# Ordering of shared PSUM banks around the rotary step and the gated branch merge in a hand-synchronised attention, retention and MoE block

A Trainium2 kernel in raw Bass, reviewed for correctness before it was run.

## The reference

~~~python
import math
import jax
import jax.numpy as jnp
from jax import lax
import numpy as np
D_MODEL = 1024
BATCH = 1
SEQ = 256
DEPTH = 1
NORM_EPS = 1e-5
ATT_HEAD_DIM = 128
ATT_HEADS_PER_GROUP = 4
DILATED_GROUPS = ((128, 1), (512, 4), (2048, 16))
N_ATT_GROUPS = len(DILATED_GROUPS)
N_ATT_HEADS = N_ATT_GROUPS * ATT_HEADS_PER_GROUP
ATT_OUT_WIDTH = ATT_HEADS_PER_GROUP * ATT_HEAD_DIM
REL_BUCKETS = 32
REL_MAX_DIST = 2048
RET_HEADS = 4
RET_DK = 128
RET_DV = 256
RET_CHUNK = 128
ROPE_BASE = 10000.0
PROJ_SPLITS = (
    N_ATT_HEADS * ATT_HEAD_DIM, N_ATT_HEADS * ATT_HEAD_DIM, N_ATT_HEADS * ATT_HEAD_DIM,
    RET_HEADS * RET_DK, RET_HEADS * RET_DK,
    RET_HEADS * RET_DV, RET_HEADS * RET_DV,
    D_MODEL, D_MODEL,
)
PROJ_WIDTH = sum(PROJ_SPLITS)
PROJ_OFFSETS = tuple(int(v) for v in np.cumsum(PROJ_SPLITS)[:-1])
N_EXPERTS = 32
TOP_K = 4
D_EXPERT = 1024
SWIGLU_LIMIT = 7.0
SWIGLU_ALPHA = 1.702
MOE_BLOCK = 256
kernel_name = "hybrid_dilated_retention_moe_block"
def rmsnorm(x, g):
    xf = x.astype(jnp.float32)
    y = xf * lax.rsqrt(jnp.mean(xf * xf, axis=-1, keepdims=True) + NORM_EPS)
    return (y * g.astype(jnp.float32)).astype(x.dtype)
def t5_bucket(dist):
    max_exact = REL_BUCKETS // 2
    d_f = jnp.maximum(dist, 1).astype(jnp.float32)
    large = max_exact + (jnp.log(d_f / max_exact) / math.log(REL_MAX_DIST / max_exact)
                         * (REL_BUCKETS - max_exact)).astype(jnp.int32)
    large = jnp.minimum(large, REL_BUCKETS - 1)
    return jnp.where(dist < max_exact, dist, large)
def dilated_window_attention(q, k, v, rel_bias, dilation, n_steps):
    B, S, H, E = q.shape
    L = S // dilation
    nb = -(-L // n_steps)
    Lp = nb * n_steps
    def to_blocks(t):
        t = t.reshape(B, L, dilation, H, E).transpose(0, 2, 1, 3, 4)
        t = jnp.pad(t, ((0, 0), (0, 0), (0, Lp - L), (0, 0), (0, 0)))
        return t.reshape(B, dilation, nb, n_steps, H, E)
    def with_prev(t):
        prev = jnp.pad(t, ((0, 0), (0, 0), (1, 0), (0, 0), (0, 0), (0, 0)))[:, :, :-1]
        return jnp.concatenate([prev, t], axis=3)
    qb = to_blocks(q)
    kw = with_prev(to_blocks(k))
    vw = with_prev(to_blocks(v))
    qi = jnp.arange(n_steps)[:, None]
    kj = jnp.arange(2 * n_steps)[None, :]
    step_dist = qi + n_steps - kj
    band = (step_dist >= 0) & (step_dist <= n_steps)
    key_step = jnp.arange(nb)[:, None] * n_steps + kj - n_steps
    valid = band[None] & (key_step >= 0)[:, None, :]
    bias = rel_bias[t5_bucket(jnp.maximum(step_dist, 0) * dilation)]
    bias = bias.astype(jnp.float32).transpose(2, 0, 1)
    scale = E ** -0.5
    logits = jnp.einsum('brnqhe,brnkhe->brnhqk', qb, kw).astype(jnp.float32) * scale + bias
    logits = jnp.where(valid[None, None, :, None], logits, -jnp.inf)
    m = jnp.max(logits, axis=-1, keepdims=True)
    p = jnp.exp(logits - m)
    denom = jnp.sum(p, axis=-1)
    o = jnp.einsum('brnhqk,brnkhe->brnqhe', p, vw.astype(jnp.float32))
    o = o / denom.transpose(0, 1, 2, 4, 3)[..., None]
    lse = (m[..., 0] + jnp.log(denom)).transpose(0, 1, 2, 4, 3)
    o = o.reshape(B, dilation, Lp, H, E)[:, :, :L].transpose(0, 2, 1, 3, 4).reshape(B, S, H, E)
    lse = lse.reshape(B, dilation, Lp, H)[:, :, :L].transpose(0, 2, 1, 3).reshape(B, S, H)
    return o, lse
def rotary(t):
    S, E = t.shape[1], t.shape[-1]
    inv = ROPE_BASE ** (-jnp.arange(0, E, 2, dtype=jnp.float32) / E)
    ang = jnp.arange(S, dtype=jnp.float32)[:, None] * inv[None]
    cos = jnp.cos(ang)[None, :, None, :]
    sin = jnp.sin(ang)[None, :, None, :]
    tf = t.astype(jnp.float32)
    t1, t2 = tf[..., 0::2], tf[..., 1::2]
    return jnp.stack([t1 * cos - t2 * sin, t1 * sin + t2 * cos], axis=-1).reshape(t.shape)
def retention_chunkwise(q, k, v):
    B, S, H, dk = q.shape
    dv = v.shape[-1]
    C = RET_CHUNK
    nc = S // C
    log_g = jnp.log(1.0 - 2.0 ** (-5.0 - jnp.arange(H, dtype=jnp.float32)))
    idx = jnp.arange(C, dtype=jnp.float32)
    diff = idx[:, None] - idx[None, :]
    decay = jnp.where(diff >= 0, jnp.exp(jnp.maximum(diff, 0.0)[None] * log_g[:, None, None]), 0.0)
    xi = jnp.exp((idx + 1.0)[:, None] * log_g[None])
    zeta = jnp.exp((C - 1.0 - idx)[:, None] * log_g[None])
    g_chunk = jnp.exp(C * log_g)
    qc = q.reshape(B, nc, C, H, dk)
    kc = k.reshape(B, nc, C, H, dk)
    vc = v.reshape(B, nc, C, H, dv)
    scores = jnp.einsum('bnihd,bnjhd->bnhij', qc, kc) * decay
    inner = jnp.einsum('bnhij,bnjhe->bnihe', scores, vc)
    def step(R, xs):
        q_n, k_n, v_n = xs
        cross = jnp.einsum('bihd,bhde->bihe', q_n, R) * xi[None, :, :, None]
        R = R * g_chunk[None, :, None, None] + jnp.einsum('bjhd,bjhe->bhde', k_n * zeta[None, :, :, None], v_n)
        return R, cross
    R0 = jnp.zeros((B, H, dk, dv), jnp.float32)
    _, cross = lax.scan(step, R0, (qc.transpose(1, 0, 2, 3, 4), kc.transpose(1, 0, 2, 3, 4),
                                   vc.transpose(1, 0, 2, 3, 4)))
    cross = cross.transpose(1, 0, 2, 3, 4)
    return (inner + cross).reshape(B, S, H, dv)
def moe_ffn(h, w_router, b_router, w1, b1, w2, b2):
    B, S, D = h.shape
    T = B * S
    M = MOE_BLOCK
    F = D_EXPERT
    xt = h.reshape(T, D)
    logits = (xt @ w_router + b_router).astype(jnp.float32)
    top_vals, top_idx = lax.top_k(logits, TOP_K)
    gates = jax.nn.softmax(top_vals, axis=-1)
    A = T * TOP_K
    e_flat = top_idx.reshape(A)
    tok_flat = jnp.broadcast_to(jnp.arange(T, dtype=jnp.int32)[:, None], (T, TOP_K)).reshape(A)
    w_flat = gates.reshape(A)
    order = jnp.argsort(e_flat)
    e_sorted = e_flat[order]
    tok_sorted = tok_flat[order]
    w_sorted = w_flat[order]
    counts = jnp.bincount(e_flat, length=N_EXPERTS)
    padded = ((counts + M - 1) // M) * M
    start = jnp.cumsum(counts) - counts
    pend = jnp.cumsum(padded)
    pstart = pend - padded
    pos = pstart[e_sorted] + jnp.arange(A) - start[e_sorted]
    nblk = -(-A // M) + N_EXPERTS
    P = nblk * M
    buf_tok = jnp.full((P,), T, jnp.int32).at[pos].set(tok_sorted)
    buf_w = jnp.zeros((P,), jnp.float32).at[pos].set(w_sorted)
    blk_expert = jnp.minimum(jnp.searchsorted(pend, jnp.arange(nblk) * M, side='right'), N_EXPERTS - 1)
    x_pad = jnp.concatenate([xt, jnp.zeros((1, D), xt.dtype)], axis=0)
    def expert_block(args):
        tok, e = args
        xb = x_pad[tok]
        gu = xb @ w1[e] + b1[e]
        gate = jnp.minimum(gu[:, :F], SWIGLU_LIMIT)
        up = jnp.clip(gu[:, F:], -SWIGLU_LIMIT, SWIGLU_LIMIT)
        act = (up + 1.0) * gate * jax.nn.sigmoid(SWIGLU_ALPHA * gate)
        return act @ w2[e] + b2[e]
    yb = lax.map(expert_block, (buf_tok.reshape(nblk, M), blk_expert))
    y = yb.reshape(P, D) * buf_w[:, None].astype(yb.dtype)
    out = jnp.zeros((T + 1, D), yb.dtype).at[buf_tok].add(y)[:T]
    return out.reshape(B, S, D).astype(h.dtype)
def setup_inputs(seed: int = 0) -> dict:
    key = jax.random.key(seed)
    ks = jax.random.split(key, 16)
    D = D_MODEL
    nrm = jax.random.normal
    ret_w = RET_HEADS * RET_DV
    return {
        "x": nrm(ks[0], (BATCH, SEQ, D), jnp.float32),
        "norm_mix_g": 1.0 + 0.02 * nrm(ks[1], (DEPTH, D), jnp.float32),
        "w_in": nrm(ks[2], (DEPTH, D, PROJ_WIDTH), jnp.float32) * D ** -0.5,
        "rel_bias": 0.5 * nrm(ks[3], (REL_BUCKETS, N_ATT_HEADS), jnp.float32),
        "w_att_branch": nrm(ks[4], (DEPTH, ATT_OUT_WIDTH, D), jnp.float32) * ATT_OUT_WIDTH ** -0.5,
        "w_ret_branch": nrm(ks[5], (DEPTH, ret_w, D), jnp.float32) * ret_w ** -0.5,
        "w_out": nrm(ks[6], (DEPTH, D, D), jnp.float32) * D ** -0.5,
        "norm_ffn_g": 1.0 + 0.02 * nrm(ks[7], (DEPTH, D), jnp.float32),
        "w_router": nrm(ks[8], (DEPTH, D, N_EXPERTS), jnp.float32) * D ** -0.5,
        "b_router": 0.01 * nrm(ks[9], (DEPTH, N_EXPERTS), jnp.float32),
        "w1": nrm(ks[10], (DEPTH, N_EXPERTS, D, 2 * D_EXPERT), jnp.float32) * D ** -0.5,
        "b1": 0.01 * nrm(ks[11], (DEPTH, N_EXPERTS, 2 * D_EXPERT), jnp.float32),
        "w2": nrm(ks[12], (DEPTH, N_EXPERTS, D_EXPERT, D), jnp.float32) * D_EXPERT ** -0.5,
        "b2": 0.01 * nrm(ks[13], (DEPTH, N_EXPERTS, D), jnp.float32),
        "norm_final_g": 1.0 + 0.02 * nrm(ks[14], (D,), jnp.float32),
    }
def reference(x, norm_mix_g, w_in, rel_bias, w_att_branch, w_ret_branch, w_out, norm_ffn_g,
              w_router, b_router, w1, b1, w2, b2, norm_final_g):
    B, S, D = x.shape
    for layer in range(DEPTH):
        h = rmsnorm(x, norm_mix_g[layer])
        proj = h @ w_in[layer]
        q_a, k_a, v_a, q_r, k_r, v_r, g_r, gate_a, gate_r = jnp.split(proj, PROJ_OFFSETS, axis=-1)
        q_a = q_a.reshape(B, S, N_ATT_HEADS, ATT_HEAD_DIM)
        k_a = k_a.reshape(B, S, N_ATT_HEADS, ATT_HEAD_DIM)
        v_a = v_a.reshape(B, S, N_ATT_HEADS, ATT_HEAD_DIM)
        outs, lses = [], []
        for g, (window, dilation) in enumerate(DILATED_GROUPS):
            hs = slice(g * ATT_HEADS_PER_GROUP, (g + 1) * ATT_HEADS_PER_GROUP)
            o_g, lse_g = dilated_window_attention(q_a[:, :, hs], k_a[:, :, hs], v_a[:, :, hs],
                                                  rel_bias[:, hs], dilation, window // dilation)
            outs.append(o_g)
            lses.append(lse_g)
        wts = jax.nn.softmax(jnp.stack(lses, axis=0), axis=0)
        att = jnp.sum(wts[..., None] * jnp.stack(outs, axis=0), axis=0)
        att = att.reshape(B, S, ATT_OUT_WIDTH).astype(x.dtype)
        q_r = rotary(q_r.reshape(B, S, RET_HEADS, RET_DK))
        k_r = rotary(k_r.reshape(B, S, RET_HEADS, RET_DK)) * RET_DK ** -0.5
        v_r = v_r.reshape(B, S, RET_HEADS, RET_DV).astype(jnp.float32)
        ret = retention_chunkwise(q_r, k_r, v_r)
        mu = jnp.mean(ret, axis=-1, keepdims=True)
        var = jnp.mean(jnp.square(ret - mu), axis=-1, keepdims=True)
        ret = (ret - mu) * lax.rsqrt(var + NORM_EPS)
        ret = (jax.nn.silu(g_r.astype(jnp.float32)) * ret.reshape(B, S, RET_HEADS * RET_DV)).astype(x.dtype)
        merged = (jax.nn.sigmoid(gate_a) * (att @ w_att_branch[layer])
                  + jax.nn.sigmoid(gate_r) * (ret @ w_ret_branch[layer]))
        x = x + merged @ w_out[layer]
        hf = rmsnorm(x, norm_ffn_g[layer])
        x = x + moe_ffn(hf, w_router[layer], b_router[layer], w1[layer], b1[layer], w2[layer], b2[layer])
    return rmsnorm(x, norm_final_g)
_drawn_inputs = setup_inputs
def setup_inputs(seed=0):
    import zlib
    import numpy as np
    out = dict(_drawn_inputs(seed))
    spreads = {}
    factors = {'b1': 8.0, 'b2': 8.0, 'norm_final_g': 2.874}
    for name, (base, spread) in spreads.items():
        noise = np.random.default_rng([zlib.crc32(name.encode()), seed]).standard_normal(out[name].shape)
        drawn = base * np.exp(spread * noise) if base else spread * noise
        out[name] = jnp.asarray(drawn.astype(out[name].dtype))
    for name, factor in factors.items():
        out[name] = (out[name] * factor).astype(out[name].dtype)
    return out
~~~

## The kernel before

This version failed with a data race:

~~~text
PsumBankConflict: PSUM bank conflict (core 0): PE WRITE(ps) and the earlier DVE READ(ps) both use PSUM bank 6, partitions 0-31, and nothing orders them: the earlier instruction is DVE instruction #13 and engine PE is only synchronized with DVE instructions through #12. Two engines may not access one 2048-byte PSUM bank within the same 32-partition quadrant at the same time, reads included and whether or not their bytes overlap (here partitions 0-127 on DVE and 0-127 on PE): the bank is one single-ported RAM per partition and the hardware does not arbitrate. On trn2 the NEFF runs to completion and NRT reports TRAINIUM_NC_ERROR_TYPE_PSUM_COLLISION (NRT_EXEC_COMPLETED_WITH_ERR, code 1004), a colliding read can return corrupted data and a colliding Activation or DVE write is mostly dropped; measured for every pairing of a PE write, an Activation read or write and a DVE read or write in one block, clean across quadrants and across banks. Order the two with a semaphore wait, or put them on different banks. (neuron-cc's scheduler fences such pairs, in a pass concourse does not run; Tile serializes the accesses to each PSUM bank.)
Prior Instruction I-1907 : DVE TensorTensor wait:S[rotated_pairs]>=2 out=[dt.float32@w2_ring_set+4096:[[8192, 128], [1, 1024]]] in=[dt.float32@ps_set+3072:[[4096, 128], [1, 1024]], dt.float32@A_QK_set+8576:[[10240, 128], [0, 4], [1, 256]]] op=AluOpType.mult  update:S[rotary_done]++1
[cut]
~~~

Parts that the change does not touch are left out, as marked.

~~~python
from contextlib import ExitStack
import numpy as np
import concourse.bass as bass
from concourse import mybir
ALU = mybir.AluOpType
ACT = mybir.ActivationFunctionType
AX = mybir.AxisListType
F32 = mybir.dt.float32
BF16 = mybir.dt.bfloat16
I32 = mybir.dt.int32
U32 = mybir.dt.uint32
P = 128
D = 1024
T = 256
KC = D // P
TT = T // P
EPS = 1e-5
HALF = 512
SLOTS = 4
GROUPS = 3
N_ATT_HEADS = SLOTS * GROUPS
WINDOWS = ((128, 1), (512, 4), (2048, 16))
ATT_SCALE = 128.0 ** -0.5
REL_BUCKETS, REL_MAX_DIST = 32, 2048
MASKED = -1.0e30
RH = 4
DV = 256
N_EXP = 32
TOP_K = 4
F = 1024
CAP = 64
FQ = F // P
LIMIT = 7.0
ALPHA = 1.702
MAX_EXTRA = 16
GROUP_COLS = [0, 512, 1024, 1536, 2048, 2560, 4608, 5120,
              3072, 3584, 4096, 5632, 6144, 6656, 7168,
              7680, 8192, 8704, 9216]
N_GROUPS = len(GROUP_COLS)
QK_GROUPS = 8
W_BUFS = 4
def host_constants():
# ... lines 43 to 59 left out
    slot = np.tile(np.arange(CAP, dtype=f), (P, 2))
# ... lines 61 to 74 left out
    item = np.tile((P - np.arange(P, dtype=f)), (1, 1))
    e_of = np.tile(np.arange(N_EXP, dtype=f), (P, 1))
    return {"c_early": early, "c_lasting": lasting, "c_decay": decay, "c_onehot": onehot,
            "c_mask": mask, "c_item": item, "c_expert": e_of}
def hybrid_block_kernel(nc, x_in, g_mix, w_in, rel_bias, w_att, w_ret, w_out, g_ffn, w_router, b_router,
                        w1, b1, w2, b2, g_final, c_early, c_lasting, c_decay, c_onehot, c_mask, c_item,
                        c_expert, out):
    with ExitStack() as ctx:
        def sb(name, shape, dt=F32):
            return ctx.enter_context(nc.sbuf_tensor(name, shape, dt))
        def sem(name):
            return ctx.enter_context(nc.semaphore(name))
        ps = ctx.enter_context(nc.psum_tensor("ps", [P, 8, HALF], F32))
# ... lines 88 to 97 left out
        A_QK = sb("A_QK", [P, 8192 + 2048])
        A_W = sb("A_W", [P, 8192])
        A_PT = sb("A_PT", [P, 2304])
# ... lines 101 to 147 left out
        XT = A_W[:, 2048:2560].rearrange("p (k s) -> p k s", k=KC)
# ... lines 149 to 163 left out
        scratch = nc.dram_tensor("bias_scratch", (N_ATT_HEADS, 384), F32, kind="Internal").ap()
# ... lines 165 to 201 left out
        s_proj = sem("projection_done")
        s_proje = sem("projection_stored")
        s_rotm = sem("rotated_pairs")
        s_rotd = sem("rotary_done")
        s_sc = sem("scores_done")
        s_sce = sem("scores_stored")
# ... lines 208 to 354 left out
        def _(act):
# ... lines 356 to 379 left out
            def store_projection(g):
                b = 2 * (g % 2)
                act.wait_ge(s_proj, g + 1)
                if g < 8:
                    act.activation(A_QK[:, g * 1024:(g + 1) * 1024], bank(b, 2), ACT.Copy).then_inc(s_proje, 1)
                elif g < 11:
                    act.activation(vA[:, :, (g - 8) * HALF:(g - 7) * HALF], ps[:, b:b + 2, :], ACT.Copy).then_inc(s_proje, 1)
                elif g < 13:
                    act.activation(vR[:, :, (g - 11) * HALF:(g - 10) * HALF], ps[:, b:b + 2, :], ACT.Copy).then_inc(s_proje, 1)
                elif g < 15:
                    if g == 13:
                        act.wait_ge(s_pt, SLOTS * GROUPS)
                    act.activation(gr[:, :, (g - 13) * HALF:(g - 12) * HALF], ps[:, b:b + 2, :], ACT.Silu).then_inc(s_proje, 1)
                else:
                    to = (gateA, gateR)[(g - 15) // 2][:, 4 * ((g - 15) % 2):4 * ((g - 15) % 2) + 4, :]
                    act.activation(to.rearrange("p c t -> p (c t)"), bank(b, 2), ACT.Sigmoid).then_inc(s_proje, 1)
            def exps(s):
                act.wait_ge(s_max, s + 1)
# ... lines 398 to 429 left out
                if t:
                    act.wait_ge(s_sq, TT + t)
                act.activation(junk, xb[:, t, :], ACT.Square, accum_out=ssq[:, t:t + 1]).then_inc(s_sq, 1)
            act.wait_ge(s_ms, 2)
            act.activation(rstd, rstd, ACT.Sqrt).then_inc(s_root, 1)
            for b in range(4):
                act.wait_ge(s_xt, b + 1)
                act.activation(xnT[:, 2 * b:2 * b + 2, :].rearrange("p c t -> p (c t)"), bank(b), ACT.Copy)\
                    .then_inc(s_xte, 1)
            act.dma_start(b2_sb, b2).then_inc(s_b2, 16)
            for t in range(TT):
                act.wait_ge(s_tk, t + 1)
                act.activation(top[:, t * 64 + 16:t * 64 + 20], top[:, t * 64:t * 64 + 4], ACT.Exp,
                               bias=top[:, t * 64 + 24:t * 64 + 25],
                               accum_out=top[:, t * 64 + 25:t * 64 + 26]).then_inc(s_tke, 1)
            act.wait_ge(s_h, 2 * TT)
            act.dma_start(gain[:, :], bass.AP(g_final.tensor, 0, [[0, P], [1, D]])).then_inc(s_gain, 16)
            act.wait_ge(s_gtp, 1)
            act.activation(gT, ps[0:N_EXP, 6, 0:T], ACT.Copy).then_inc(s_gte, 1)
            def store_x(s, i):
                act.wait_ge(s.gathered, i + 1)
                act.wait_ge(s.w1_used, i * KC)
                act.activation(XT.rearrange("p k s -> p (k s)"), bank(6), ACT.Copy).then_inc(s.x, 1)
            def sigmoid(s, i):
                act.wait_ge(s.g, i + 1)
                act.activation(sg, gl, ACT.Sigmoid, scale=ALPHA).then_inc(s.sig, 1)
            def store_act_low(s, i):
                act.wait_ge(s.at, i * 2 + 1)
                act.activation(actT[:, 0:256], ps[:, 6, 0:256], ACT.Copy).then_inc(s.at_lo, 1)
            store_x(main, 0)
            with act.Fori(0, N_EXP) as i:
                sigmoid(main, i)
                store_x(main, i + 1)
                store_act_low(main, i)
            act.wait_ge(s_table, 1)
            n = act.value_load(list_i[0:1, 0:1], min_val=0, max_val=MAX_EXTRA)
            with act.If(n > 0):
                with act.Fori(0, n) as i:
                    store_x(extra, i)
                    sigmoid(extra, i)
                    store_act_low(extra, i)
            for t in range(TT):
                act.wait_ge(s_x2, TT + t + 1)
                if t:
                    act.wait_ge(s_sq, 2 * TT + t)
                act.activation(junk, xb[:, t, :], ACT.Square, accum_out=ssq[:, t:t + 1]).then_inc(s_sq, 1)
            act.wait_ge(s_ms, 3)
            act.activation(rstd, rstd, ACT.Sqrt).then_inc(s_root, 1)
        @block.tensor
        def _(pe):
            def transposes(src, first_bank, done):
                for c in range(KC):
                    for t in range(TT):
                        o = (c % 2) * T + t * P
                        mm = pe.transpose(ps[:, first_bank + c // 2, o:o + P], src[:, t, c * P:(c + 1) * P], ident)
                    if c % 2:
                        mm.then_inc(done, 1)
            pe.wait_ge(s_last, 16)
            pe.wait_ge(s_biasin, 48)
            pe.matmul(ps[0:N_ATT_HEADS, 7, 0:384], rel_sb, onehot_sb, start=True, stop=True).then_inc(s_tabp, 1)
            pe.wait_ge(s_h, TT)
            transposes(xb, 0, s_ht)
            pe.wait_ge(s_early, 16)
            pe.wait_ge(s_toep, 16)
            for n in range(6):
                if n >= 4:
                    pe.wait_ge(s_flipe, n - 3)
                else:
                    pe.wait_ge(s_tabd, 1)
                pe.matmul(bank(4 + n % 4), flip, toep_up[:, n * HALF:(n + 1) * HALF], start=True, stop=True)\
                    .then_inc(s_flip, 1)
            def project(g):
                w, b = win[g % W_BUFS], 2 * (g % 2)
                pe.wait_ge(s_win[g % W_BUFS], 32 * (g // W_BUFS + 1))
                if g == 0:
                    pe.wait_ge(s_hte, 4)
                elif g >= 2:
                    pe.wait_ge(s_proje, g - 1)
                if g < 8 or g >= 15:
                    for c in range(4):
                        for k in range(KC):
                            mm = pe.matmul(ps[:, b + c // 2, (c % 2) * T:(c % 2 + 1) * T], w[:, k, c * P:(c + 1) * P],
                                           hT[:, k, :], start=(k == 0), stop=(k == KC - 1))
                else:
                    for t in range(TT):
                        for k in range(KC):
                            mm = pe.matmul(bank(b + t), hT[:, k, t * P:(t + 1) * P], w[:, k, :],
                                           start=(k == 0), stop=(k == KC - 1))
                mm.then_inc(s_proj, 1)
            def rotate_pairs():
                pe.wait_ge(s_early, 16)
                pe.wait_ge(s_proje, 8)
                pe.wait_ge(s_flipe, 6)
                for i in range(2):
                    for h in range(RH):
                        mm = pe.matmul(psf[:, 4 * HALF + (4 * i + h) * T:4 * HALF + (4 * i + h + 1) * T], rot,
                                       qk[:, 6 + i, h, :], start=True, stop=True)
                    mm.then_inc(s_rotm, 1)
            def scores(s):
                if s == 0:
                    pe.wait_ge(s_rotd, 2)
                else:
                    pe.wait_ge(s_pte, GROUPS * s)
                for g in range(GROUPS):
                    pe.matmul(psf[:, 4 * HALF + g * T:4 * HALF + (g + 1) * T], qk[:, g, s, P:T], qk[:, 3 + g, s, :],
                              start=True, stop=True)
                for g in range(GROUPS):
                    mm = pe.matmul(ps[:, 6, g * P:(g + 1) * P], qk[:, g, s, 0:P], qk[:, 3 + g, s, 0:P],
                                   start=True, stop=True)
                mm.then_inc(s_sc, 1)
            def transpose_probs(s):
                pe.wait_ge(s_diag, 2 * (s + 1))
                for g in range(GROUPS):
                    for n, (tile, k) in enumerate(((0, 0), (1, 0), (1, 1))):
                        mm = pe.matmul(ps[:, 4 + g, n * P:(n + 1) * P], probs[:, s % 2, g, (tile + k) * P:(tile + k + 1) * P],
                                       diag[:, 2 * s + tile, :], start=True, stop=True)
                    mm.then_inc(s_pt, 1)
            def attend(s):
                pe.wait_ge(s_pte, GROUPS * (s + 1))
                pe.wait_ge(s_proje, 11)
                if s == SLOTS - 1:
                    pe.wait_ge(s_rse, RH)
                elif s:
                    pe.wait_ge(s_pve, s)
                for g in range(GROUPS):
                    c = (g * SLOTS + s) * P
                    pe.matmul(ps[:, 7, 0:T], vA[:, 0, c:c + P], ptb[:, s % 2, g, 0:T],
                              start=(g == 0), stop=False)
                    mm = pe.matmul(ps[:, 7, P:T], vA[:, 1, c:c + P], ptb[:, s % 2, g, T:384],
                                   start=False, stop=(g == GROUPS - 1))
                mm.then_inc(s_pv, 1)
            def ret_scores():
                pe.wait_ge(s_rotd, 4)
                pe.wait_ge(s_pte, GROUPS * SLOTS)
                for h in range(RH):
                    if h == 3:
                        pe.wait_ge(s_pve, 3)
                    pe.matmul(ps[:, 4 + h, 0:T], qk[:, 7, h, 0:P], qk[:, 6, h, :], start=True, stop=True)
                    pe.matmul(ps[:, 4 + h, T:384], qk[:, 7, h, P:T], qk[:, 6, h, P:T], start=True, stop=True)\
                        .then_inc(s_rs, 1)
            def ret_out():
                pe.wait_ge(s_rse, RH)
                pe.wait_ge(s_proje, 13)
                for t in range(TT):
                    if t == 1:
                        pe.wait_ge(s_pve, 4)
                    for h in range(RH):
                        o = psf[:, (4 + 2 * t) * HALF + h * DV:(4 + 2 * t) * HALF + (h + 1) * DV]
                        mm = pe.matmul(o, st[:, h, t * P:(t + 1) * P], vR[:, 0, h * DV:(h + 1) * DV],
                                       start=True, stop=(t == 0))
                        if t == 1:
                            mm = pe.matmul(o, st[:, h, T:384], vR[:, 1, h * DV:(h + 1) * DV], start=False, stop=True)
                    mm.then_inc(s_ro, 1)
            for g in range(9):
                project(g)
            rotate_pairs()
            project(9)
            scores(0)
            for s in range(SLOTS):
                project(10 + s)
                transpose_probs(s)
                if s >= 1:
                    attend(s - 1)
                if s + 1 < SLOTS:
                    scores(s + 1)
            ret_scores()
            project(14)
            attend(SLOTS - 1)
            ret_out()
            project(15)
            project(16)
            pe.wait_ge(s_rg, 2)
            transposes(gr, 4, s_rt)
            project(17)
            project(18)
            pe.wait_ge(s_watt, 16)
            pe.wait_ge(s_pve, SLOTS)
            pe.wait_ge(s_wret, 32)
            pe.wait_ge(s_rte, 4)
            for j in range(4):
                b = 2 * (j % 2)
                if j < 2:
                    pe.wait_ge(s_proje, 18 + j)
                else:
                    pe.wait_ge(s_mg, j - 1)
                for i in range(2):
                    c = 2 * j + i
                    for k in range(4):
                        pe.matmul(ps[:, b, i * T:(i + 1) * T], watt[:, k, c * P:(c + 1) * P], attT[:, k, :],
                                  start=(k == 0), stop=(k == 3))
                for i in range(2):
                    c = 2 * j + i
                    for k in range(KC):
                        mm = pe.matmul(ps[:, b + 1, i * T:(i + 1) * T], wret[:, k, c * P:(c + 1) * P], retT[:, k, :],
                                       start=(k == 0), stop=(k == KC - 1))
                mm.then_inc(s_br, 1)
            pe.wait_ge(s_wouta, 16)
            pe.wait_ge(s_woutb, 16)
            for k in range(KC):
                pe.wait_ge(s_mg, k // 2 + 1)
                for t in range(TT):
                    for half in range(2):
                        mm = pe.matmul(bank(4 + 2 * t + half), mergedT[:, k, t * P:(t + 1) * P],
                                       wout[:, k, half * HALF:(half + 1) * HALF], start=(k == 0), stop=(k == KC - 1))
                    if k == KC - 1:
                        mm.then_inc(s_wo, 1)
            pe.wait_ge(s_h, 2 * TT)
            transposes(xn, 0, s_xt)
            pe.wait_ge(s_small, 64)
            pe.wait_ge(s_xte, 4)
            pe.wait_ge(s_x2, TT)
            for t in range(TT):
                for k in range(KC):
                    mm = pe.matmul(ps[:, 4, t * N_EXP:(t + 1) * N_EXP], xnT[:, k, t * P:(t + 1) * P], wr_sb[:, k, :],
                                   start=(k == 0), stop=(k == KC - 1))
            mm.then_inc(s_lg, 1)
            pe.wait_ge(s_bf, 2)
            pe.wait_ge(s_mask, TT)
            pe.matmul(ps[:, 5, 0:32], before_bf[:, :], mask_bf[:, 0, :], start=True, stop=True)
            pe.matmul(ps[:, 5, 32:64], before_bf[:, :], mask_bf[:, 1, :], start=True, stop=False)
            pe.matmul(ps[:, 5, 32:64], ones_bf[:, :], mask_bf[:, 0, :], start=False, stop=True)
            pe.matmul(ps[:, 5, 64:96], ones_bf[:, :], mask_bf[:, 0, :], start=True, stop=False)
            pe.matmul(ps[:, 5, 64:96], ones_bf[:, :], mask_bf[:, 1, :], start=False, stop=True).then_inc(s_pos, 1)
            for t in range(TT):
                mm = pe.transpose(ps[0:N_EXP, 6, t * P:(t + 1) * P], gates[:, t, 0:N_EXP], ident)
            mm.then_inc(s_gtp, 1)
            pe.wait_ge(s_gte, 1)
            pe.wait_ge(s_b2, 16)
            for t in range(TT):
                for half in range(2):
                    mm = pe.matmul(bank(2 * t + half), gT[:, t * P:(t + 1) * P], b2_sb[:, half * HALF:(half + 1) * HALF],
                                   start=True, stop=True)
            mm.then_inc(s_bias2, 1)
            def gather(s, i):
                pe.wait_ge(s.slots, i + 1)
                for k in range(KC):
                    for part in range(3):
                        for t in range(TT):
                            mm = pe.matmul(ps[:, 6, k * CAP:(k + 1) * CAP], xs[:, part, t, k * P:(k + 1) * P],
                                           s_one[:, t, :], start=(part == 0 and t == 0), stop=(part == 2 and t == 1))
                mm.then_inc(s.gathered, 1)
            def hidden(s, i):
                pe.wait_ge(s.b1, i * 16 + 16)
                pe.wait_ge(s.x, i + 1)
                pe.wait_ge(s.act, i)
                for c in range(4):
                    o = ps[CAP * (c % 2):CAP * (c % 2) + CAP, 4 + c // 2, :]
                    mm = pe.matmul(o, first_row, b1_row[:, c * HALF:(c + 1) * HALF], start=True, stop=False)
                mm.then_inc(s.b1_used, 1)
                for k in range(KC):
                    pe.wait_ge(s.w1[k], i * 16 + 16)
                    for c in range(4):
                        o = ps[CAP * (c % 2):CAP * (c % 2) + CAP, 4 + c // 2, :]
                        mm = pe.matmul(o, XT[:, k, :], w1_ring[:, k, c * HALF:(c + 1) * HALF],
                                       start=False, stop=(k == KC - 1))
                    mm.then_inc(s.w1_used, 1)
            def transpose_act(s, i):
                pe.wait_ge(s.act, i + 1)
                for j in range(4):
                    if j == 2:
                        pe.wait_ge(s.ye, i)
                    mm = pe.transpose(ps[:, 6 + j // 2, (j % 2) * P:(j % 2 + 1) * P], act_sb[:, j * P:(j + 1) * P], ident)
                    if j % 2:
                        mm.then_inc(s.at, 1)
            def project_down(s, i):
                pe.wait_ge(s.at_lo, i + 1)
                pe.wait_ge(s.at_hi, i + 1)
                for n, q in enumerate((0, 1, 2, 3, 4, 5, 6, 7)):
                    if q % 2 == 0:
                        pe.wait_ge(s.w2[q // 2], i * 16 + 16)
                    for c in range(2):
                        lhs = actT[:, (q % 4) * P + (q // 4) * CAP:(q % 4) * P + (q // 4) * CAP + CAP]
                        mm = pe.matmul(ps[CAP * c:CAP * c + CAP, 7, :], lhs, w2_ring[:, q, c * HALF:(c + 1) * HALF],
                                       start=(n == 0), stop=(n == FQ - 1))
                    if q % 2:
                        mm.then_inc(s.w2_used, 1)
            def transpose_slots(s, i):
                pe.wait_ge(s.wslots, i + 1)
                pe.wait_ge(s.at_lo, i + 1)
                for t in range(TT):
                    mm = pe.transpose(ps[:, 6, t * P:(t + 1) * P], s_w[:, t, :], ident)
# ... lines 711 to 738 left out
                    project_down(extra, i)
                    transpose_slots(extra, i)
                    scatter(extra, i + 1)
        @block.vector
        def _(dve):
            chain = [0]
            def link(ins):
                chain[0] += 1
                ins.then_inc(s_dve, 1)
                dve.wait_ge(s_dve, chain[0])
            def root_mean_square(n):
                dve.wait_ge(s_sq, n * TT)
                dve.tensor_scalar(rstd, ssq, 1.0 / D, EPS, ALU.mult, ALU.add).then_inc(s_ms, 1)
                dve.wait_ge(s_root, n)
                link(dve.reciprocal(rstd, rstd))
            dve.wait_ge(s_tabp, 1)
            dve.tensor_tensor(tab_sb, ps[0:N_ATT_HEADS, 7, 0:384], mask_sb, ALU.add).then_inc(s_tabd, 1)
            root_mean_square(1)
            dve.wait_ge(s_gain, 16)
            for t in range(TT):
                dve.scalar_tensor_tensor(xb[:, t, :], xb[:, t, :], rstd[:, t:t + 1], gain[:, :],
                                         ALU.mult, ALU.mult).then_inc(s_h, 1)
            for b in range(4):
                dve.wait_ge(s_ht, b + 1)
                dve.tensor_copy(hT[:, 2 * b:2 * b + 2, :].rearrange("p c t -> p (c t)"), bank(b)).then_inc(s_hte, 1)
            cos4 = cosT.rearrange("p (a t) -> p a t", a=1).broadcast_to([P, 4, T])
            sin4 = sinT.rearrange("p (a t) -> p a t", a=1).broadcast_to([P, 4, T])
            rt4 = rtmp.rearrange("p (a t) -> p a t", a=4)
            for i in range(2):
                dve.wait_ge(s_rotm, i + 1)
                dve.tensor_tensor(rt4, bank(4 + 2 * i, 2).rearrange("p (a t) -> p a t", a=4), sin4, ALU.mult)\
                    .then_inc(s_rotd, 1)
                link(dve.tensor_tensor(qk[:, 6 + i, :, :], qk[:, 6 + i, :, :], cos4, ALU.mult))
                dve.wait_ge(s_rotd, 2 * i + 1)
                dve.tensor_tensor(qk[:, 6 + i, :, :], qk[:, 6 + i, :, :], rt4, ALU.add).then_inc(s_rotd, 1)
                dve.wait_ge(s_rotd, 2 * i + 2)
            dve.wait_ge(s_flipe, 6)
            def store_scores(s):
                dve.wait_ge(s_sc, s + 1)
                if s >= 2:
                    dve.wait_ge(s_pt, GROUPS * (s - 1))
                p3 = psf[:, 4 * HALF:4 * HALF + GROUPS * T].rearrange("p (g k) -> p g k", g=GROUPS)
                p2 = ps[:, 6, 0:GROUPS * P].rearrange("p (g k) -> p g k", g=GROUPS)
                heads = toep[:, s:N_ATT_HEADS:SLOTS, :]
                b = s % 2
                dve.scalar_tensor_tensor(probs[:, b, :, P:384], p3, ATT_SCALE, heads, ALU.mult, ALU.add)
                link(dve.scalar_tensor_tensor(probs[:, b, :, 0:P], p2, ATT_SCALE, heads[:, :, P:T], ALU.mult, ALU.add))
                dve.tensor_reduce(maxes[:, 2 * s:2 * s + 1], probs[:, b, :, 0:P], AX.XY, ALU.max)
                link(dve.tensor_reduce(maxes[:, 2 * s + 1:2 * s + 2], probs[:, b, :, P:384], AX.XY, ALU.max))
                dve.tensor_scalar(negmax[:, 2 * s:2 * s + 2], maxes[:, 2 * s:2 * s + 2], -1.0, None, ALU.mult)\
                    .then_inc(s_max, 1)
            def softmax_scales(s):
                dve.wait_ge(s_exp, 2 * s + 2)
                link(dve.reciprocal(rden[:, 2 * s:2 * s + 2], denom[:, 2 * s:2 * s + 2]))
                for t in range(TT):
                    dve.tensor_scalar(diag[:, 2 * s + t, :], ident, rden[:, 2 * s + t:2 * s + t + 1], None, ALU.mult)\
                        .then_inc(s_diag, 1)
            def store_att(s):
                dve.wait_ge(s_pv, s + 1)
                dve.tensor_copy(attT[:, s, :], ps[:, 7, 0:T]).then_inc(s_pve, 1)
            dve.wait_ge(s_last, 16)
            for s in range(SLOTS):
                if s >= 2:
                    store_att(s - 2)
                store_scores(s)
                softmax_scales(s)
            store_att(2)
            dve.wait_ge(s_decay, 16)
            for h in range(RH):
                dve.wait_ge(s_rs, h + 1)
                dve.tensor_tensor(st[:, h, 0:T], ps[:, 4 + h, 0:T], decay[:, h, :], ALU.mult)
                dve.tensor_tensor(st[:, h, T:384], ps[:, 4 + h, T:384], decay[:, h, 0:P], ALU.mult).then_inc(s_rse, 1)
            store_att(3)
            def ret_head(t, h):
                return psf[:, (4 + 2 * t) * HALF + h * DV:(4 + 2 * t) * HALF + (h + 1) * DV]
            for t in range(TT):
                dve.wait_ge(s_ro, t + 1)
                for h in range(RH):
                    last = dve.bn_stats(bns[:, 4 * t + h, :], ret_head(t, h))
            link(last)
            for n in range(8):
                last = dve.bn_aggr(mv[:, n, :], bns[:, n, :])
            link(last)
            dve.tensor_scalar(rrstd, mv[:, :, 1], EPS, None, ALU.add).then_inc(s_rv, 1)
            dve.wait_ge(s_rr, 1)
            link(dve.reciprocal(rrstd, rrstd))
            dve.wait_ge(s_proje, 15)
            for t in range(TT):
                for h in range(RH):
                    n = 4 * t + h
                    last = dve.tensor_scalar(gr[:, t, h * DV:(h + 1) * DV], gr[:, t, h * DV:(h + 1) * DV],
                                             rrstd[:, n:n + 1], None, ALU.mult)
                link(last)
                for h in range(RH):
                    n = 4 * t + h
                    last = dve.scalar_tensor_tensor(gr[:, t, h * DV:(h + 1) * DV], ret_head(t, h), mv[:, n, 0:1],
                                                    gr[:, t, h * DV:(h + 1) * DV], ALU.subtract, ALU.mult)
                last.then_inc(s_rg, 1)
            for j in range(4):
                dve.wait_ge(s_br, j + 1)
                if j == 0:
                    dve.wait_ge(s_proje, 19)
                b = 2 * (j % 2)
                mg = mergedT[:, 2 * j:2 * j + 2, :].rearrange("p c t -> p (c t)")
                ga = gateA[:, 2 * j:2 * j + 2, :].rearrange("p c t -> p (c t)")
                gg = gateR[:, 2 * j:2 * j + 2, :].rearrange("p c t -> p (c t)")
                dve.tensor_tensor(mg, bank(b), ga, ALU.mult)
                link(dve.tensor_tensor(gg, bank(b + 1), gg, ALU.mult))
                dve.tensor_tensor(mg, mg, gg, ALU.add).then_inc(s_mg, 1)
            for t in range(TT):
                dve.wait_ge(s_x[t], 32)
                dve.wait_ge(s_wo, t + 1)
                dve.tensor_tensor(xb[:, t, :], xb[:, t, :], bank(4 + 2 * t, 2), ALU.add).then_inc(s_x2, 1)
            root_mean_square(2)
            dve.wait_ge(s_gain, 32)
            for t in range(TT):
                dve.scalar_tensor_tensor(xn[:, t, :], xb[:, t, :], rstd[:, t:t + 1], gain[:, :],
                                         ALU.mult, ALU.mult).then_inc(s_h, 1)
            dve.wait_ge(s_h, 2 * TT)
            rest = A_W[:, 0:2048]
            xn_f = xn.rearrange("p t d -> p (t d)")
            part = [xs[:, n, :, :].rearrange("p t d -> p (t d)") for n in range(3)]
            rest = A_W[:, 2048:4096]
            link(dve.tensor_copy(part[0], xn_f))
            link(dve.tensor_tensor(rest, xn_f, part[0], ALU.subtract))
            link(dve.tensor_copy(part[1], rest))
            link(dve.tensor_tensor(rest, rest, part[1], ALU.subtract))
            link(dve.tensor_copy(part[2], rest))
            dve.wait_ge(s_small, 64)
            dve.wait_ge(s_lg, 1)
            lg = [top[:, t * 64 + 32:t * 64 + 64] for t in range(TT)]
            for t in range(TT):
                last = dve.tensor_tensor(lg[t], ps[:, 4, t * N_EXP:(t + 1) * N_EXP], br_sb[:, :], ALU.add)
            link(last)
            for t in range(TT):
                last = dve.max(top[:, t * 64:t * 64 + 8], lg[t])
            link(last)
            for t in range(TT):
                dve.tensor_scalar(top[:, t * 64 + 24:t * 64 + 25], top[:, t * 64:t * 64 + 1], -1.0, None, ALU.mult)\
                    .then_inc(s_tk, 1)
                last = dve.max_index(top[:, t * 64 + 8:t * 64 + 16].bitcast(U32), top[:, t * 64:t * 64 + 8], lg[t])
            link(last)
            chosen = A_W[:, 4096:4096 + 2 * TT * TOP_K * N_EXP].rearrange("p (m t j e) -> p m t j e", m=2, t=TT, j=TOP_K)
            for t in range(TT):
                last = dve.tensor_copy(top[:, t * 64 + 20:t * 64 + 24], top[:, t * 64 + 8:t * 64 + 12].bitcast(U32))
            link(last)
            dve.wait_ge(s_tke, TT)
            for t in range(TT):
                last = dve.reciprocal(top[:, t * 64 + 26:t * 64 + 27], top[:, t * 64 + 25:t * 64 + 26])
            link(last)
            for t in range(TT):
                last = dve.tensor_scalar(top[:, t * 64 + 16:t * 64 + 20], top[:, t * 64 + 16:t * 64 + 20],
                                         top[:, t * 64 + 26:t * 64 + 27], None, ALU.mult)
            link(last)
            for t in range(TT):
                for j in range(TOP_K):
                    idx = top[:, t * 64 + 20 + j:t * 64 + 21 + j]
                    dve.tensor_scalar(chosen[:, 0, t, j, :], expert_sb[:, :], idx, None, ALU.is_equal)
                    last = dve.tensor_scalar(chosen[:, 1, t, j, :], expert_sb[:, :], idx,
                                             top[:, t * 64 + 16 + j:t * 64 + 17 + j], ALU.is_equal, ALU.mult)
            link(last)
            for t in range(TT):
                dve.tensor_reduce(gates[:, t, 0:N_EXP], chosen[:, 1, t, :, :].rearrange("p j e -> p e j"), AX.X, ALU.add)
                last = dve.tensor_reduce(mask_f[:, t, :], chosen[:, 0, t, :, :].rearrange("p j e -> p e j"), AX.X, ALU.add)
            link(last)
            for t in range(TT):
                dve.tensor_copy(mask_bf[:, t, :], mask_f[:, t, :]).then_inc(s_mask, 1)
            for b in range(1, 4):
                dve.tensor_copy(gates[:, :, b * N_EXP:(b + 1) * N_EXP], gates[:, :, 0:N_EXP])
            dve.wait_ge(s_pos, 1)
            for t in range(TT):
                last = dve.scalar_tensor_tensor(posm[:, t, 0:N_EXP], ps[:, 5, t * 32:(t + 1) * 32], 1.0, mask_f[:, t, :],
                                                ALU.add, ALU.mult)
            link(last)
            for b in (3, 2, 1):
                dve.tensor_scalar(posm[:, :, b * N_EXP:(b + 1) * N_EXP], posm[:, :, 0:N_EXP], -1.0 - b * CAP, None, ALU.add)
            link(dve.tensor_scalar(lists[0:1, 96:128], ps[0:1, 5, 64:96], 0.0, None, ALU.add))
            link(dve.tensor_scalar(posm[:, :, 0:N_EXP], posm[:, :, 0:N_EXP], -1.0, None, ALU.add))
            keys = top[0:1, 0:128]
            for b in range(4):
                last = dve.tensor_scalar(keys[:, b * N_EXP:(b + 1) * N_EXP], lists[0:1, 96:128],
                                         float(b * CAP) if b else 1.0e9, None, ALU.is_gt)
            link(last)
            link(dve.tensor_reduce(lists[0:1, 64:65], keys, AX.X, ALU.add))
            link(dve.tensor_copy(list_i[0:1, 0:1], lists[0:1, 64:65]))
            link(dve.tensor_tensor(keys, keys, item_sb[:, :], ALU.mult))
            link(dve.max(lists[0:1, 64:72], keys))
            link(dve.match_replace(keys, lists[0:1, 64:72], keys, 0.0))
            link(dve.max(lists[0:1, 72:80], keys))
            link(dve.tensor_scalar(lists[0:1, 64:80], lists[0:1, 64:80], -1.0, float(P), ALU.mult, ALU.add))
            link(dve.tensor_scalar(lists[0:1, 64:80], lists[0:1, 64:80], float(P - 1), None, ALU.min))
            dve.tensor_copy(list_i[0:1, 16:32], lists[0:1, 64:80])
            for b in range(1, 4):
                last = dve.tensor_scalar(lists[0:1, 80:96] if b == 1 else lists[0:1, 96 + 16 * (b - 2):112 + 16 * (b - 2)],
                                         lists[0:1, 64:80], float(b * N_EXP), -float(N_EXP), ALU.is_ge, ALU.mult)
            link(last)
            for b in range(3):
                link(dve.tensor_tensor(lists[0:1, 64:80], lists[0:1, 64:80], lists[0:1, 80 + 16 * b:96 + 16 * b], ALU.add))
            dve.tensor_copy(list_i[0:1, 32:48], lists[0:1, 64:80]).then_inc(s_table, 1)
            dve.wait_ge(s_table, 1)
            dve.wait_ge(s_zero, 1)
            def slots(s, i, col):
                dve.wait_ge(s.gathered, i)
# ... lines 942 to 999 left out
_INS = ["x", "norm_mix_g", "w_in", "rel_bias", "w_att_branch", "w_ret_branch", "w_out", "norm_ffn_g",
        "w_router", "b_router", "w1", "b1", "w2", "b2", "norm_final_g"]
def kernel(**inputs):
# ... lines 1003 to 1008 left out
    def declare(name, a):
        arrays[name] = a
        args.append(nc.dram_tensor(name, a.shape, _mybir.dt.from_np(a.dtype), kind="ExternalInput").ap())
# ... lines 1012 to 1018 left out
    args.append(nc.dram_tensor("out_0", (T, D), F32, kind="ExternalOutput").ap())
# ... lines 1020 to 1023 left out
~~~

## The change

The change removes PSUM bank conflicts between the tensor engine and its readers. The first attention scores now wait until the second rotary product has been read out of PSUM. The branch projections swap their two bank pairs, so that the first trip uses the pair freed by projection 17 and the second uses the pair freed by projection 18. The vector engine's merge uses the same pairs and waits only for the gate projections that each trip needs.

~~~diff
--- before.py
+++ after.py
@@ -526,9 +526,9 @@
                                        qk[:, 6 + i, h, :], start=True, stop=True)
                     mm.then_inc(s_rotm, 1)
             def scores(s):
                 if s == 0:
-                    pe.wait_ge(s_rotd, 2)
+                    pe.wait_ge(s_rotd, 3)
                 else:
                     pe.wait_ge(s_pte, GROUPS * s)
                 for g in range(GROUPS):
                     pe.matmul(psf[:, 4 * HALF + g * T:4 * HALF + (g + 1) * T], qk[:, g, s, P:T], qk[:, 3 + g, s, :],
@@ -606,9 +606,9 @@
             pe.wait_ge(s_pve, SLOTS)
             pe.wait_ge(s_wret, 32)
             pe.wait_ge(s_rte, 4)
             for j in range(4):
-                b = 2 * (j % 2)
+                b = 2 * ((j + 1) % 2)
                 if j < 2:
                     pe.wait_ge(s_proje, 18 + j)
                 else:
                     pe.wait_ge(s_mg, j - 1)
@@ -835,11 +835,10 @@
                                                     gr[:, t, h * DV:(h + 1) * DV], ALU.subtract, ALU.mult)
                 last.then_inc(s_rg, 1)
             for j in range(4):
                 dve.wait_ge(s_br, j + 1)
-                if j == 0:
-                    dve.wait_ge(s_proje, 19)
-                b = 2 * (j % 2)
+                dve.wait_ge(s_proje, 18 + j // 2)
+                b = 2 * ((j + 1) % 2)
                 mg = mergedT[:, 2 * j:2 * j + 2, :].rearrange("p c t -> p (c t)")
                 ga = gateA[:, 2 * j:2 * j + 2, :].rearrange("p c t -> p (c t)")
                 gg = gateR[:, 2 * j:2 * j + 2, :].rearrange("p c t -> p (c t)")
                 dve.tensor_tensor(mg, bank(b), ga, ALU.mult)
~~~

## The check

The check is the build for the chip, then a run in the instruction-level simulator with its race detector on. The run must end, and the outputs must be finite and agree with the reference within bounds. The ways it can end:

A. it passes
B. a data race: two accesses to the same memory (SBUF, PSUM or DRAM) that nothing orders, a PSUM bank conflict among them
C. a semaphore race: a wait that different increments can meet, or an increment or clear that is not ordered with a wait and can change what the wait sees
D. deadlock or hang: instructions wait on each other for ever, whether the build finds the cycle, the simulator stops, or the run times out
E. NaN or inf turns up in an output or on the way
F. wrong values: finite, but they differ from the reference by more than the check allows
G. a read of memory that was never written or still holds another tile's data, or an access out of bounds
H. the build refuses the kernel: no space, an operand or instruction that the hardware rules do not allow, or a check of the builder such as low-precision accumulation
I. the chip stops the program with an error

## The review, before the run

**Scores against rotary.** `rotate_pairs()` fills banks 4-5 for i=0 and banks 6-7 for i=1. DVE raises `s_rotd` four times:
- 1: the product that reads banks 4-5.
- 2: the add for i=0, SBUF only.
- 3: the product that reads banks 6-7.
- 4: the add for i=1, SBUF only.

`scores(0)` writes banks 4, half of 5, and 6. The old wait for 2 left the bank 6 read open, which is the reported conflict. `pe.wait_ge(s_rotd, 3)` covers both PSUM reads.

The add still in flight touches `qk[:, 7]` and `rtmp`. Scores read only `qk[:, 0..5]`, already ordered by `s_proje >= 8`. `ret_scores` keeps its wait for 4. `attend(0)`, the next writer of bank 7, follows in PE order.

No cycle arises. The third increment needs `s_rotm >= 2`, raised earlier by PE, and DVE waits on nothing that PE issues after it.

**Branch banks on PE.** `project(g)` uses `b = 2 * (g % 2)`, so g=17 occupies banks 2-3 and g=18 occupies banks 0-1. With `b = 2 * ((j + 1) % 2)`:
- j=0 takes banks 2-3 after `s_proje >= 18`, so ACT has stored g=17.
- j=1 takes banks 0-1 after `s_proje >= 19`, so ACT has stored g=18.
- j=2 takes banks 2-3 after `s_mg >= 1`, so DVE has finished j=0.
- j=3 takes banks 0-1 after `s_mg >= 2`, so DVE has finished j=1.

The old parity put j=0 on banks 0-1 while ACT could still be reading g=18 there. The swap closes that.

**Merge on DVE.** The bank formula matches PE. Gate chunks 0-3 come from g=15 and g=17, chunks 4-7 from g=16 and g=18. Trips 0 and 1 use chunks 0-3 and wait for 18; trips 2 and 3 use chunks 4-7 and wait for 19. `18 + j // 2` gives exactly those numbers.

The weaker wait lets ACT's store of g=18 overlap trip 0. That store reads banks 0-1 and writes `gateR[:, 4:8]`. DVE then reads banks 2-3 and writes `gateR[:, 0:2]` and `mergedT[:, 0:2]`. Trip 1 reads banks 0-1 only after `s_br >= 2`, which PE raises after its own wait for 19, so ACT is ordered transitively. `s_proje` is raised by ACT alone, in order, so no other increment can meet these waits.

**After the merge.** The output projection writes banks 4-7, and PE has already waited `s_rte >= 4`. `transposes(xn, 0, s_xt)` reuses banks 0-3 after `s_h >= 4`, later in DVE order than all four merge trips. The parity swap breaks neither.

**Untouched code beyond the old stopping point.**
- Bank 7 alternates between `attend`, `ret_scores` and `ret_out`. The `s_pve` waits of 1, 2, 3 and 4 and `s_rse >= 4` order every hand-over.
- Banks 4-6 go from scores to transposed probabilities through `s_diag`, and back through `s_pte`.
- `probs` is reused two trips later behind `s_pt >= 3 * (s - 1)`.
- Accumulation groups in one bank run one after another, or occupy different quadrants as in `hidden`.
- `GROUP_COLS` agrees with the reference's split offsets.

Shapes and dtypes do not change, only waits and the banks used, so the build rules and numerics are as before.

**Least trusted.** The earlier run stopped at the rotary conflict, so this text gives no evidence that the later phases were exercised. The ACT order in the attention section, the aliases of `mergedT` and the gates, and part of the expert loop are not shown. A second unordered pair there is the main remaining risk.

Chances: A 0.81, B 0.08, C 0.01, D 0.03, E 0.01, F 0.03, G 0.01, H 0.01, I 0.01.

Forecast: A

## The result

The version passed the check.

## Why

**Scores after rotary.** The earlier run decides this one. DVE instructions in printed order, waits not counted, are: the bias-table add (1), two for the mean square (2-3), two gain products (4-5), four copies to `hT` (6-9), then rotary trip 0 with product, cosine product and add (10-12), then the product of trip 1 (13). The report names the read of bank 6 as #13 and says PE was synchronized "through #12".

That matches the old wait for 2, since #12 is the add that raises `s_rotd` to 2. #13 is the third raise, so `pe.wait_ge(s_rotd, 3)` reaches exactly the read that was left open. It covers banks 4-5 as well, read at the first raise.

- One less is the failing version.
- A wait for 4 would also be met, but holds PE behind SBUF work that the scores do not need.
- A wait for 5 would not be met by the printed code, because the loop raises `s_rotd` four times in all.

The cosine product and the add of trip 1 may still run beside the scores. They touch `qk[:, 7]`, while the scores read `qk[:, 0..5]`.

**Branch banks.** `w, b = win[g % W_BUFS], 2 * (g % 2)` puts projection 17 on banks 2-3 and projection 18 on banks 0-1. With `b = 2 * ((j + 1) % 2)`, trip 0 takes banks 2-3 after `s_proje >= 18`, and trip 1 takes banks 0-1 after `s_proje >= 19`. Each wait now names the ACT store that frees the pair about to be written. Trips 2 and 3 wait for `s_mg >= 1` and `s_mg >= 2`, the DVE merges that freed the same pairs.

The parity must change on both engines. Changed only on PE, trip 0 of DVE would have read banks 0-1, which hold projection 18 or the sums of trip 1, while the sums of trip 0 were in banks 2-3.

**Gates in the merge.** Projections 15 and 17 fill gate chunks 0-3, and 16 and 18 fill chunks 4-7. Trips 0-1 read chunks 0-3 and trips 2-3 read chunks 4-7, which agrees with `dve.wait_ge(s_proje, 18 + j // 2)`. On trip 0, unless the left-out source of `s_rte` rules it out, ACT may still be storing projection 18. It then reads banks 0-1 and writes `gateR[:, 4:8]`, while DVE reads banks 2-3 and writes `gateR[:, 0:2]`. From trip 1 on, `s_br` also carries the order, because PE waits for 19 before it issues that trip's matmuls.

**What is not settled.** The failing run stopped at the rotary conflict, so it says nothing of the old branch parity. No PE wait whose source is printed orders PE's old trip 0 behind the store of projection 18. `pe.wait_ge(s_rte, 4)` might have, but the lines that raise `s_rte` are left out. No run is shown of a version with only the rotary wait raised, nor of one with the parity changed on one engine alone. For the left-out lines, the ACT sequence in attention and parts of the expert loop among them, the pass is the only evidence.

## On a chip

The conflict report says that the hardware does not arbitrate a PSUM bank, so a chip run depends on the same waits that satisfied the race detector; no chip run is shown. The ScalarE page of the Trainium skill says that functions such as exp and sqrt are table approximations with measured error; with no chip run shown, whether the output stays within the bounds on silicon is also open.

## The review in hindsight

The forecast was right. Two steps decided it: counting the four raises of `s_rotd` and marking which of them end a PSUM read, and working out the bank pairs of projections 17 and 18 against the new trip parity. It also followed the weaker DVE wait down to the gate chunks and found the overlap with ACT disjoint.

One statement went further than the printed code. "The old parity put j=0 on banks 0-1 while ACT could still be reading g=18 there" depends on what raises `s_rte`, which PE waits for just before the loop and whose source is left out. No run shows a conflict there. The forecast does not hang on it, since the new parity is safe either way.

The review did not say that `s_br` already implies the DVE waits on `s_proje` on every trip, because PE passes at least the same counts before it raises `s_br`. Its list of work in flight beside the scores leaves out the cosine product of trip 1, which touches the same `qk[:, 7]` as the add.

## What to carry to other kernels

When one semaphore is raised by several instructions of a loop, number the raises and mark which ones end a read of the shared bank; a wait one short of that raise can leave a bank conflict, as the failing run shows. A report that says "only synchronized with DVE instructions through #12" can be checked by counting instructions in the code. When two phases alternate over the same bank pairs, write out the last user of each pair, match the writing engine's wait to the read that frees that pair, and check that the reading engine uses the same pair and waits for the writer. The PSUM page of the Trainium skill asks for guarding by bank and quadrant, not by address.
